# A change to a kernel

A Trainium2 kernel in Tile. Each change is traced through the code before it is run; then its result is given, and at the end why.

## The inputs

From the reference program:

~~~python
D_MODEL = 1024
BATCH = 1
SEQ = 512
DEPTH = 2
N_A_LAYERS = (DEPTH + 1) // 2
N_B_LAYERS = DEPTH - N_A_LAYERS
GDN_HEADS = 8
GDN_HEAD_DIM = 128
GDN_WIDTH = GDN_HEADS * GDN_HEAD_DIM
GDN_CONV = 4
GDN_CHUNK = 64
NSA_HEADS = 16
NSA_GROUPS = 4
NSA_HPG = NSA_HEADS // NSA_GROUPS
NSA_HEAD_DIM = 64
NSA_WIDTH = NSA_HEADS * NSA_HEAD_DIM
CMP_BLOCK = 32
CMP_STRIDE = 16
CMP_HIDDEN = 2 * NSA_HEAD_DIM
SEL_BLOCK = 64
TOP_N = 16
WINDOW = 512
Q_BLOCK = 128
N_BRANCHES = 3
N_KV_PARTS = 2 * N_BRANCHES
REL_BUCKETS = 32
REL_MAX_DIST = 128
MOE_GROUPS = 4
MOE_EXPERTS_PER_GROUP = 4
MOE_EXPERTS = MOE_GROUPS * MOE_EXPERTS_PER_GROUP
MOE_TOP_K = 2
MOE_HIDDEN = 256
DEEPNORM_ALPHA = (2 * DEPTH) ** 0.25
DEEPNORM_BETA = (8 * DEPTH) ** -0.25
LN_EPS = 1e-5
NORM_EPS = 1e-6
NEG_INF = -1e30
CHUNK = 64
EPS = 1e-6
NEG_INF_2 = -1e30
N_BRANCH = 3
BR_WIDTH = 512
SGU_BLOCK = 128
SGU_GROUPS = 8
SGU_GROUP_DIM = BR_WIDTH // SGU_GROUPS
MLA_HEADS = 8
MLA_NOPE = 64
MLA_ROPE = 32
MLA_V = 64
def setup_inputs(seed=0):
    out = dict(first_inputs(seed))
    for name, value in second_inputs(seed + 1).items():
        if name != "x":
            out[name + "_2"] = value
    return out
def setup_inputs(seed=0):
    import zlib
    import numpy as np
    out = dict(_drawn_inputs(seed))
    spreads = {}
    factors = {'gdn_norm_w': 6.586,
     'cmp_k_pos': 8.0,
     'cmp_v_pos': 2.831,
     'moe_b_grp': 3.454,
     'moe_b_rt': 6.01,
     'sgu_ln_b_2': 4.929,
     'mla_q_norm_g_2': 4.828,
     'mla_kv_norm_g_2': 3.101}
    for name, (base, spread) in spreads.items():
        noise = np.random.default_rng([zlib.crc32(name.encode()), seed]).standard_normal(out[name].shape)
        drawn = base * np.exp(spread * noise) if base else spread * noise
        out[name] = jnp.asarray(drawn.astype(out[name].dtype))
    for name, factor in factors.items():
        out[name] = (out[name] * factor).astype(out[name].dtype)
    return out
~~~

## The kernel

This version passes the check below. Parts that the changes do not touch are left out, as marked.

~~~python
import math
from contextlib import ExitStack, contextmanager
import ml_dtypes
import numpy as np
import concourse.bass as bass
import concourse.tile as tile
from concourse import mybir
from concourse._compat import with_exitstack
F32 = mybir.dt.float32
F32R = mybir.dt.float32r
BF = mybir.dt.bfloat16
I32 = mybir.dt.int32
# ... lines 13 to 17 left out
D = 1024
# ... lines 19 to 52 left out
class Net:
    def __init__(self, ctx, tc, I, out, dbg):
# ... lines 55 to 58 left out
        self.lnp = ctx.enter_context(tc.tile_pool(name="lnp", bufs=1))
# ... lines 60 to 186 left out
def gdn(net, xt, aside):
# ... lines 188 to 191 left out
    with ExitStack() as cx:
# ... lines 193 to 217 left out
        with ExitStack() as c1:
# ... lines 219 to 226 left out
            net.split(wabh, wabl, wab)
            XN = p1.tile([128, 32, 64], F32, name="XN")
            A67 = p1.tile([128, 32, 96], F32, name="A67")
            G.memset(XT, 0.0)
            G.memset(XN, 0.0)
            ab = net.psum("br")
            for k in range(8):
                net.mm3(ab[:16], wabh[:, k * 16:k * 16 + 16], wabl[:, k * 16:k * 16 + 16], xh[:, k], xl[:, k],
                        k == 0, k == 7)
            abs_ = p1.tile([16, T], F32, name="abs_")
            V.tensor_copy(abs_, ab[:16])
            tp = net.psum("tp", (128, 4, 128))
            for t in range(NT):
                PE.transpose(tp[:, t, :16], abs_[:, t * 128:t * 128 + 128], net.ident[:16, :16])
            v3 = lambda n: st[n].rearrange("p (t h) -> p t h", h=8)
            bc = lambda a: a.unsqueeze(1).to_broadcast([128, 4, 8])
            V.tensor_tensor(v3("g"), tp[:, :, 0:8], bc(row[:, 128:136]), op=OP.add)
            V.scalar_tensor_tensor(st["t0"], st["g"], -1.0, st["g"], op0=OP.mult, op1=OP.max)
            S.activation(v3("beta"), tp[:, :, 8:16], AF.Tanh, scale=0.5)
            S.activation(st["t0"], st["t0"], AF.Exp, scale=-1.0)
            ea = gp.tile([128, 8], F32, name="ea")
            S.activation(ea, row[:, 136:144], AF.Exp)
            S.activation(st["t0"], st["t0"], AF.Ln, bias=1.0)
            V.tensor_scalar(st["beta"], st["beta"], 0.5, 0.5, op0=OP.mult, op1=OP.add)
            V.scalar_tensor_tensor(st["g"], st["g"], 0.0, st["t0"], op0=OP.max, op1=OP.add)
            V.scalar_tensor_tensor(v3("g"), v3("g"), -1.0, bc(ea), op0=OP.mult, op1=OP.mult)
            gps = net.psum("br")
            PE.matmul(gps[:, :32], lhsT=net.c["triu"], rhs=st["g"], start=True, stop=True)
            V.tensor_copy(st["gc"], gps[:, :32])
            tg = net.psum("tp", (128, 4, 128))
            PE.transpose(tg[:32, 0], st["gc"], net.ident)
            gct = gp.tile([32, 128], F32, name="gct")
            V.tensor_copy(gct, tg[:32, 0])
            nc.scalar.dma_start(gcd.rearrange("t h s -> (t h) s"), gct)
            S.activation(st["eg"], st["gc"], AF.Exp)
            def conv_silu(c, ps, dst, eng):
                acc = pz.tile([128, T], F32, name="acc", tag="acc", bufs=2)
                th = pz.tile([128, T], F32, name="th", tag="th", bufs=2)
                S.activation(acc, ps, AF.Copy, scale=cw[:, c * 4 + 3:c * 4 + 4])
                for j in range(1, 4):
                    V.scalar_tensor_tensor(acc[:, j:], ps[:, :T - j], cw[:, c * 4 + 3 - j:c * 4 + 4 - j],
                                           acc[:, j:], op0=OP.mult, op1=OP.add)
                S.activation(th, acc, AF.Tanh, scale=0.5)
                if eng is V:
                    V.scalar_tensor_tensor(dst, th, 1.0, acc, op0=OP.add, op1=OP.mult)
                else:
                    S.activation(th, th, AF.Copy, bias=1.0)
                    G.tensor_tensor(dst, th, acc, op=OP.mult)
            sq = p1.tile([128, 128], F32, name="sq")
            def inv_norm(i, h, key, out):
                def evac(b, m, tp):
                    for t in range(NT):
                        S.activation(sq, tp[:, t], AF.Square, accum_out=st[key][:, t * 8 + h:t * 8 + h + 1])
                net.transpose_tile(lambda t: kq[:, h, i, t * 128:t * 128 + 128], NT, evac)
                V.tensor_scalar(st["t1"][:, h::8], st[key][:, h::8], 4e-6, None, op0=OP.add)
                net.rpow(out[:, h::8], st["t1"][:, h::8])
            def k_head(h):
                inv_norm(0, h, "ssk", st["abk"])
                c = lambda n: st[n][:, h::8]
                V.scalar_tensor_tensor(c("vb"), c("beta"), 0.5, c("abk"), op0=OP.mult, op1=OP.mult)
                V.tensor_tensor(c("abk"), c("abk"), c("abk"), op=OP.mult)
                V.tensor_tensor(c("abk"), c("abk"), c("beta"), op=OP.mult)
                V.scalar_tensor_tensor(c("nb"), c("abk"), -1.0, c("eg"), op0=OP.mult, op1=OP.mult)
                R = p1.tile([128, NT, 128], F32, name="R", tag="R", bufs=2)
                nc.scalar.dma_start(R, gcd[:, h].partition_broadcast(128))
                d1 = p1.tile([128, NT, 128], F32, name="d1", tag="d1", bufs=2)
                V.tensor_tensor(d1, c("gc").unsqueeze(2).to_broadcast([128, NT, 128]), R, op=OP.subtract)
                G.tensor_tensor(d1, d1, net.c["m_a"].unsqueeze(1).to_broadcast([128, NT, 128]), op=OP.add)
                S.activation(d1, d1, AF.Exp)
                A = p1.tile([128, NT, 128], F32, name="A", tag="A", bufs=2)
                kk = net.psum("br", (128, NT, 128))
                for t in range(NT):
                    ts = slice(t * 128, t * 128 + 128)
                    PE.matmul(kk[:, t], lhsT=kq[:, h, 0, ts], rhs=kq[:, h, 0, ts], start=True, stop=True)
                for t in range(NT):
                    V.scalar_tensor_tensor(A[:, t], kk[:, t], st["abk"][:, t * 8 + h:t * 8 + h + 1], d1[:, t],
                                           op0=OP.mult, op1=OP.mult)
                for b in range(4):
                    s = slice(b * 32, b * 32 + 32)
                    nc.scalar.dma_start(AD[b, :, h].rearrange("t r j -> r t j"), A[s, :, s])
# ... lines 307 to 318 stand in the diff
                V.tensor_scalar(c("rqs"), c("rqs"), 128.0 ** -0.5, None, op0=OP.mult)
                V.scalar_tensor_tensor(c("rq2"), c("rqs"), 1.0 / 128.0, c("rqs"), op0=OP.mult, op1=OP.mult)
# ... lines 321 to 328 stand in the diff
            gate(1)
            AS = p1.tile([128, 32, 32], F32, name="AS")
            nc.scalar.dma_start(AS, AD.rearrange("b t h r j -> (b t h) r j"))
            X = p1.tile([128, 32, 32], F32, name="X")
            G.memset(X, 0.0)
            G.memset(X.rearrange("p r c -> p (r c)")[:, ::33], 1.0)
            tmp = p1.tile([128, 256], F32, name="tmp")
            for j in range(31):
                n, m = 31 - j, j + 1
                tv = tmp[:, :n * m].rearrange("p (n m) -> p n m", m=m)
                V.tensor_tensor(tv, AS[:, j + 1:, j:j + 1].to_broadcast([128, n, m]),
                                X[:, j:j + 1, :m].to_broadcast([128, n, m]), op=OP.mult)
                V.tensor_tensor(X[:, j + 1:, :m], X[:, j + 1:, :m], tv, op=OP.subtract)
            Xt = AS
            V.tensor_copy(Xt, X.rearrange("p r c -> p c r"))
            nc.scalar.dma_start(XD.rearrange("b h r c -> (b h) r c"), X)
            nc.scalar.dma_start(XTD.rearrange("b h r c -> (b h) r c"), Xt)
            for b in range(4):
                s = slice(b * 32, b * 32 + 32)
                nc.scalar.dma_start(XT[s, :, s], XTD[b].rearrange("h r c -> r h c"))
# ... lines 349 to 355 stand in the diff
                p = net.psum("br", (128, 8, 32))
                for h in range(8):
                    th = t * 8 + h
                    for i in range(2):
                        a, b = slice(64 * i, 64 * i + 32), slice(64 * i + 32, 64 * i + 64)
                        PE.matmul(p[a, h], lhsT=A67[b, th, 64:96], rhs=XT[b, th, b], start=True, stop=True)
                for i in range(2):
                    a = slice(64 * i, 64 * i + 32)
                    net.copy(W6[a], p[a])
                p = net.psum("br", (128, 8, 32))
                for h in range(8):
                    th = t * 8 + h
                    for i in range(2):
                        a = slice(64 * i, 64 * i + 32)
                        PE.matmul(p[a, h], lhsT=XN[a, th, 0:32], rhs=W6[a, h], start=True, stop=True)
                    PE.matmul(p[32:64, h], lhsT=W6[0:32, h], rhs=XN[0:32, th, 0:32], start=True, stop=True)
                for i in range(2):
                    a, b = slice(64 * i, 64 * i + 32), slice(64 * i + 32, 64 * i + 64)
                    S.activation(XT[a, hs, b], p[a], AF.Copy, scale=-1.0)
                V.tensor_scalar(XN[32:64, hs, 0:32], p[32:64], -1.0, None, op0=OP.mult)
                W7 = p1.tile([64, 8, 64], F32, name="W7", tag="W7")
                p = net.psum("br", (128, 8, 64))
                for h in range(8):
                    th = t * 8 + h
                    PE.matmul(p[:64, h], lhsT=A67[64:128, th, 0:64], rhs=XT[64:128, th, 64:128], start=True, stop=True)
                net.copy(W7, p[:64])
                p = net.psum("br", (128, 8, 64))
                for h in range(8):
                    th = t * 8 + h
                    PE.matmul(p[:64, h], lhsT=XN[:64, th, 0:64], rhs=W7[:, h], start=True, stop=True)
                S.activation(XT[:64, hs, 64:128], p[:64], AF.Copy, scale=-1.0)
# ... lines 387 to 392 stand in the diff
                        c = st["vb"][:, t * 8 + m:t * 8 + m + 1]
                        if t % 2:
                            S.activation(vs[:, t], tp[:, t], AF.Copy, scale=c)
                        else:
                            V.tensor_scalar(vs[:, t], tp[:, t], c, None, op0=OP.mult)
                net.transpose_tile(lambda t: vt[:, t * 128:t * 128 + 128], NT, evac)
                if m % 2:
# ... lines 400 to 405 stand in the diff
            net.phase(mm=2, tp=2, o=2, br=2)
            p3 = c2.enter_context(tc.tile_pool(name="gdn3", bufs=1))
            def prep(t):
                ts = slice(t * 128, t * 128 + 128)
                hs = slice(t * 8, t * 8 + 8)
                t2 = lambda n: p3.tile([128, 8, 128], F32, name=n, tag=n, bufs=2)
                R = t2("R")
                nc.sync.dma_start(R, gcd[t].rearrange("h s -> (h s)").partition_broadcast(128))
                d2 = t2("d2")
                for h in range(8):
                    V.scalar_tensor_tensor(d2[:, h], R[:, h], st["gc"][:, t * 8 + h:t * 8 + h + 1], net.c["m_b"],
                                           op0=OP.subtract, op1=OP.min)
                S.activation(d2, d2, AF.Exp)
                ek = p3.tile([128, 8], F32, name="ek", tag="ek", bufs=2)
                ed = p3.tile([128, 8], F32, name="ed", tag="ed", bufs=2)
                V.tensor_tensor(ek, R[:, :, 127], st["gc"][:, hs], op=OP.subtract)
                S.activation(ek, ek, AF.Exp)
                S.activation(ed, R[:, :, 127], AF.Exp)
                if t:
                    S.activation(R, R, AF.Exp)
                    V.tensor_tensor(R, kq[:, :, 1, ts], R, op=OP.mult)
                for b in range(2):
                    qk = net.psum("br")
                    for j in range(4):
                        h = b * 4 + j
                        PE.matmul(qk[:, j * 128:j * 128 + 128], lhsT=kq[:, h, 0, ts], rhs=kq[:, h, 1, ts], start=True, stop=True)
                    dv = d2[:, b * 4:b * 4 + 4].rearrange("p h c -> p (h c)")
                    V.tensor_tensor(dv, qk, dv, op=OP.mult)
                kd = None
                if t < NT - 1:
                    kd = t2("kd")
                    def k_evac(b, m, tp):
                        for j in range(m):
                            c = ek[:, b + j:b + j + 1]
                            if j % 2:
                                S.activation(kd[:, b + j], tp[:, j], AF.Copy, scale=c)
                            else:
                                V.tensor_scalar(kd[:, b + j], tp[:, j], c, None, op0=OP.mult)
                    net.transpose_tile(lambda h: kq[:, h, 0, ts], 8, k_evac)
                vp = t2("vp")
                nc.sync.dma_start(vp.rearrange("p h e -> p (h e)"), vd[ts])
                return R, d2, ed, kd, vp
            def state(t, R, d2, ed, kd, vp):
                so = p3.tile([128, 8], F32, name="so", tag="so", bufs=2)
                ops = []
                for b in range(2):
                    hb = slice(b * 4, b * 4 + 4)
                    ts = slice(t * 128, t * 128 + 128)
                    if t:
                        ks = net.psum()
                        for j in range(4):
                            PE.matmul(ks[:, j * 128:j * 128 + 128], lhsT=kq[:, b * 4 + j, 0, ts], rhs=St[:, b * 4 + j], start=True, stop=True)
                        for j in range(4):
                            h = b * 4 + j
                            V.scalar_tensor_tensor(vp[:, h], ks[:, j * 128:j * 128 + 128], st["nb"][:, t * 8 + h:t * 8 + h + 1],
                                                   vp[:, h], op0=OP.mult, op1=OP.add)
                    wp = net.psum()
                    for j in range(4):
                        h = b * 4 + j
                        PE.matmul(wp[:, j * 128:j * 128 + 128], lhsT=XT[:, t * 8 + h], rhs=vp[:, h], start=True, stop=True)
                    ws = p3.tile([128, 4, 128], F32, name="ws", tag="ws", bufs=2)
                    net.copy(ws.rearrange("p h e -> p (h e)"), wp)
                    op_ = net.psum("o", (128, 4, 128))
                    ops.append(op_)
                    for j in range(4):
                        h = b * 4 + j
                        if t:
                            PE.matmul(op_[:, j], lhsT=R[:, h], rhs=St[:, h], start=True, stop=False)
                        PE.matmul(op_[:, j], lhsT=d2[:, h], rhs=ws[:, j], start=not t, stop=True)
                    if t < NT - 1:
                        sp = net.psum("br")
                        for j in range(4):
                            PE.matmul(sp[:, j * 128:j * 128 + 128], lhsT=kd[:, b * 4 + j], rhs=ws[:, j], start=True, stop=True)
                        if t:
                            for j in range(4):
                                h = b * 4 + j
                                V.scalar_tensor_tensor(St[:, h], St[:, h], ed[:, h:h + 1], sp[:, j * 128:j * 128 + 128],
                                                       op0=OP.mult, op1=OP.add)
                        else:
                            net.copy(St[:, hb].rearrange("p h e -> p (h e)"), sp)
                    sq = p3.tile([128, 128], F32, name="sq", tag="sq")
# ... lines 487 to 515 left out
            for t in range(NT):
                ys.append(scaled(t, *state(t, *a)))
# ... lines 518 to 562 left out
def mix_out(net, l, chunks, yh, yl, resid, rp, done):
# ... lines 564 to 566 left out
    for t in range(NT):
        r = rp.tile([128, D], F32, name="r", tag="r", bufs=NT)
        nc.gpsimd.dma_start(r, resid(t))
        rt.append(r)
        stt.append(net.lnp.tile([128, 2, 6], F32, name="bst", tag="bst", bufs=4))
# ... lines 572 to 581 left out
class Moe:
    def __init__(self, net, cx, l):
        self.net, self.l, self.Y = net, l, net.Y
        nc, tc = net.nc, net.tc
        self.mp = mp = cx.enter_context(tc.tile_pool(name="moe", bufs=1))
# ... lines 587 to 603 left out
    def route(self, t, h):
# ... lines 605 to 616 left out
        self.h.append(h)
        if t == NT - 1:
            self.dispatch()
    def dispatch(self):
# ... lines 621 to 624 left out
        def s(*n, d=F32):
            name = f"q{len(self.small)}"
            self.small.append(name)
# ... lines 628 to 774 left out
    def experts(self):
# ... lines 776 to 789 left out
        def up(e, xh, xl, steps):
            pg = net.psum()
            for c in range(4):
# ... lines 793 to 795 left out
                if steps:
                    steps.pop(0)()
# ... lines 798 to 801 left out
        def down(e, hh, hl):
# ... lines 803 to 813 left out
            scat.append(sc)
        n = self.net.I[f"m_w{self.l}"].shape[0]
        with net.longer(*self.places()):
# ... lines 817 to 822 left out
            for e in range(n):
                steps = list(hs[e - 1][2]) if e else []
                if e < n - 1:
                    x.append(operand(e + 1, 8, "xe", self.xr[(e + 1) % XR]))
                    steps += x[e + 1][2]
                rows(e + XR)
                hs.append(up(e, *x[e][:2], steps))
# ... lines 830 to 833 left out
    def combine(self, done):
# ... lines 835 to 839 left out
        for t, r in enumerate(self.h):
            y = []
            for k in range(2):
                y.append(mp.tile([128, D], F32, name="yk", tag=("yo", "hT")[k], bufs=2))
# ... lines 844 to 874 left out
def _prep_nsa(i, a):
# ... lines 876 to 883 left out
    for n in "kv":
        w1.append(i[f"cmp_{n}_w1"].reshape(2, 8, 128, 128).transpose(0, 2, 1, 3).reshape(2, 128, RING))
        w2.append(i[f"cmp_{n}_w2"])
        p = i[f"cmp_{n}_pos"].T
        ps.append(np.concatenate([p, np.concatenate([p[:, 1:], np.zeros((64, 1), p.dtype)], 1)], 0))
# ... lines 889 to 947 left out
def nsa(net, xt):
# ... lines 949 to 952 left out
    with ExitStack() as cx:
# ... lines 954 to 964 left out
        with ExitStack() as c1:
# ... lines 966 to 975 left out
            for i in range(2):
# ... lines 977 to 980 left out
                Xs.append(X)
# ... lines 982 to 1020 left out
            def k_evac(m, ps):
                net.copy(kT[:, m], ps)
                if m % 2:
                    hids.append(compress(m // 2))
# ... lines 1025 to 1037 left out
        with ExitStack() as c2:
            p2 = c2.enter_context(tc.tile_pool(name="nsa2", bufs=1))
            oT = p2.tile([128, 8, T], F32, name="oT")
            def queries(g):
                qs = []
                def evac(m, ps):
                    for u in range(2):
# ... lines 1045 to 1048 left out
                        qs.append(q)
# ... lines 1050 to 1052 left out
            for g in range(4):
                qs = nq
                ks = []
                for i in range(2):
# ... lines 1057 to 1063 left out
                    ks.append((kh, kl))
# ... lines 1065 to 1093 left out
                for pr in range(2):
# ... lines 1095 to 1099 left out
                    for br in range(2):
                        kh, kl = ks[br]
                        PTs = []
                        for u in range(2):
# ... lines 1104 to 1108 left out
                            PTs.append(softmax_t(net, p2, score, tbs[u],
# ... lines 1110 to 1159 left out
class Second:
# ... lines 1161 to 1180 left out
    def run(self, done):
# ... lines 1182 to 1187 left out
        with ExitStack() as cx:
            bp = cx.enter_context(tc.tile_pool(name="sec", bufs=1))
# ... lines 1190 to 1198 left out
            def branch(n, p, y, emit, tag="br"):
                ths = []
                def g_evac(m, ps):
                    th = bp.tile([128, T], F32, name="gth", tag="th", bufs=2)
                    S.activation(th, ps, AF.Tanh, scale=0.5, bias=gb[:, n * 8 + 2 * p + m:n * 8 + 2 * p + m + 1])
                    ths.append(th)
# ... lines 1205 to 1209 left out
            vt = bp.tile([128, NT, T], F32, name="vt", tag="vt")
# ... lines 1211 to 1213 left out
            with ExitStack() as c0:
# ... lines 1215 to 1275 left out
                def keys(m):
# ... lines 1277 to 1285 left out
                    net.copy(vt[:, m], ps)
# ... lines 1287 to 1345 left out
            with ExitStack() as c2:
                ap = c2.enter_context(tc.tile_pool(name="att", bufs=1))
                def pv_pair(PTs, vt, p, i, yf):
                    o = net.psum()
                    for jt in range(NT):
                        for u_ in range(2):
                            h = 2 * p + u_
                            PE.matmul(o[u_ * 64:u_ * 64 + 64, jt * 128:], lhsT=vt[:, jt, h * 64:h * 64 + 64],
# ... lines 1354 to 1360 left out
                def banded(p):
                    ops = []
                    def evac(m, ps):
                        for u_ in range(2):
                            us = slice(u_ * 64, u_ * 64 + 64)
                            if m == 0:
# ... lines 1367 to 1369 left out
                                ops.append(a)
# ... lines 1371 to 1381 left out
                for p in range(4):
                    PTs = []
                    for u_ in range(2):
# ... lines 1385 to 1389 left out
                        PTs.append(softmax_t(net, ap, score, mask, scale=96 ** -0.5))
                    pv_pair(PTs, vt, p, 0, yf)
# ... lines 1392 to 1396 left out
                vt = bp.tile([128, NT, T], F32, name="vt", tag="vt")
                nc.sync.dma_start(vt, vd)
                yf = bp.tile([128, 4, T], F32, name="yf", tag="yf")
                for p in range(4):
# ... lines 1401 to 1403 left out
                    for u_ in range(2):
# ... lines 1405 to 1411 left out
                        PTs.append(softmax_t(net, ap, score, tb))
                    if p < 3:
                        nq = banded(p + 1)
                    pv_pair(PTs, vt, p, 1, yf)
# ... lines 1416 to 1419 left out
            with ExitStack() as c3:
                mp = c3.enter_context(tc.tile_pool(name="mrg", bufs=1))
# ... lines 1422 to 1435 left out
                for t in range(NT):
                    rt.append(mp.tile([128, D], F32, name="r", tag="r", bufs=NT))
                    sst.append(net.lnp.tile([128, 2], F32, name="ss2", tag="ss2", bufs=4))
# ... lines 1439 to 1521 left out
~~~

## The check

Each version is built for the chip and then run in the instruction-level simulator with its race detector on. The run must end, and the outputs must be finite and agree with the reference within bounds. A version can fail by a data race, a semaphore race, a deadlock, NaN or inf, wrong values, a read of memory that it has not written, or a refusal by the build. The simulator fills memory that was never written with NaN and refuses most reads of bytes that still belong to an earlier tile. Tile gives a tile its slot at its first write; tiles of one tag take their slots in the order in which the code first writes them, while other ready work may be reordered; a deadlock over slots is found when the kernel is built.

## Change 1, to the kernel above

~~~diff
--- before.py
+++ after.py
@@ -307,12 +307,15 @@
                 S.copy(A67[64:128, h::8, 0:64], A[64:128, :, 0:64])
                 G.tensor_copy(A67[32:64, h::8, 64:96], A[32:64, :, 0:32])
                 G.tensor_copy(A67[96:128, h::8, 64:96], A[96:128, :, 64:96])
+            late = []
+            def later(f, lag):
+                late.append(f)
+                while len(late) > lag:
+                    late.pop(0)()
             def k_evac(m, ps):
                 conv_silu(m, ps, kq[:, m, 0], V)
-                if m:
-                    k_head(m - 1)
+                later(lambda: k_head(m), 2)
             net.proj_t([w[j] for j in range(8)], xh, xl, k_evac)
-            k_head(7)
             def q_head(h):
                 inv_norm(1, h, "ssq", st["rqs"])
                 c = lambda n: st[n][:, h::8]
@@ -321,8 +324,7 @@
             def q_pairs(a, b):
                 def evac(m, ps):
                     conv_silu(8 + 2 * a + m, ps, kq[:, 2 * a + m, 1], G)
-                    if a + m:
-                        q_head(2 * a + m - 1)
+                    later(lambda: q_head(2 * a + m), 3)
                 net.proj_t([w[8 + j] for j in range(2 * a, 2 * b)], xh, xl, evac)
             q_pairs(0, 1)
             gate(0)
@@ -349,7 +351,6 @@
                 if b < 3:
                     nc.scalar.dma_start(XN[s, :, (b % 2) * 32:(b % 2) * 32 + 32], XD[b].rearrange("h r c -> r h c"))
             q_pairs(1, 4)
-            q_head(7)
             def invert(t):
                 hs = slice(t * 8, t * 8 + 8)
                 W6 = p1.tile([128, 8, 32], F32, name="W6", tag="W6")
@@ -387,6 +388,8 @@
             def v_evac(m, ps):
                 vt = p1.tile([128, T], F32, name="vt", tag="R", bufs=2)
                 conv_silu(16 + m, ps, vt, V)
+                later(lambda: v_head(m, vt), 1)
+            def v_head(m, vt):
                 vs = p1.tile([128, NT, 128], F32, name="vs", tag="d1", bufs=2)
                 def evac(b, n, tp):
                     for t in range(n):
@@ -400,6 +403,7 @@
                     invert(m // 2)
                 nc.scalar.dma_start(vd.rearrange("(t p) c -> p t c", p=128)[:, :, m * 128:m * 128 + 128], vs)
             net.proj_t([w[16 + j] for j in range(8)], xh, xl, v_evac)
+            later(lambda: None, 1)
             gate(2)
             net.dump("kq", kq.rearrange("p a b c -> p (a b c)"))
         with ExitStack() as c2:
~~~

### Trace

1. Hunks in order.
 - Hunk 1 adds the list `late` and `later(f, lag)`. `k_evac` now queues `k_head(m)` at lag 2, and the trailing `k_head(7)` is removed. It touches AD, A67, `st` columns, and tags R, d1 and A.
 - Hunk 2: `q_pairs` queues `q_head(2a+m)` at lag 3 on the same list.
 - Hunk 3: the trailing `q_head(7)` after `q_pairs(1, 4)` is removed.
 - Hunk 4: `v_evac` queues `v_head(m, vt)` at lag 1. `vt` has tag R with bufs=2, and `vs` has tag d1.
 - Hunk 5: `later(lambda: None, 1)` runs after the v projection.

2. Closures. Could a queued lambda see a later `m`? In `k_evac(m, ps)`, `evac(m, ps)` and `v_evac(m, ps)`, `m` is a parameter, so each call has its own cell. `a` is a parameter of `q_pairs`, and `vt` is local to each `v_evac` call. `k_head`, `q_head` and `v_head` are all bound before the first pop that calls them. This closes.

3. The k phase by hand, with lag 2.
 - m=0 leaves [k0], and m=1 leaves [k0,k1].
 - m=2 makes three entries and pops k0.
 - m=4 pops k2.
 - m=7 makes [k5,k6,k7], pops k5 and leaves [k6,k7].
 The old trailing call is gone, so heads 6 and 7 are still not emitted when `net.proj_t` for k returns. `conv_silu` has already filled `kq[:, m, 0]` for all eight, so a later run of k6 or k7 finds its operand written.

4. The first q call, `q_pairs(0, 1)`. The slice is `range(0, 2)`, so two evacuations occur, at lag 3.
 - m=0 appends q0. The list is [k6,k7,q0], length 3, and 3 > 3 is false, so nothing pops.
 - m=1 appends q1. The length is 4, so k6 pops and runs, leaving [k7,q0,q1].
 `k_head(7)` is still waiting when `q_pairs(0, 1)` returns.

5. What comes between that return and `q_pairs(1, 4)`? `gate(0)` follows, then the definition of the next part and `gate(1)`, then `nc.scalar.dma_start(AS, AD.rearrange("b t h r j -> (b t h) r j"))`. The body of `gate` is in left-out lines, but `late` is local to this block and its only visible drain is `later`. None of the printed lines here calls `later`. The AS load reads all of AD: 4 b × 4 t × 8 h = 128 partitions.

6. Who writes AD for h=7? The only printed writer is `nc.scalar.dma_start(AD[b, :, h].rearrange("t r j -> r t j"), A[s, :, s])` inside `k_head(h)`. For h=7 it runs only when k7 pops. The next pop is in `q_pairs(1, 4)`: its m=0 appends q2, giving [k7,q0,q1,q2], length 4, and k7 runs there. That is after the AS load, the 31-step solve and the stores to XD and XTD in code order.

7. Could the scheduler put the k7 store before the AS load? Dependencies follow the access order in the code. The load comes first in program order, so the later store is a write after a read and must follow it. The sixteen rows of AS with h=7 (partitions 7, 15, ..., 127) therefore receive AD bytes that no visible instruction has written. Heads 0 to 6 were written earlier, so the tensor as a whole has had a write; only a slice of it is unwritten. A test asking only whether AD was ever written would not stop it.

8. Following those bytes. Unwritten memory holds NaN. At j=0, n=31 and m=1, so `V.tensor_tensor(tv, AS[:, 1:, 0:1]..., X[:, 0:1, :1]..., op=OP.mult)` gives NaN × 1.0 = NaN on partition 7. Then `V.tensor_tensor(X[:, j + 1:, :m], X[:, j + 1:, :m], tv, op=OP.subtract)` puts NaN in X rows 1 to 31. In the middle trip j=15, n=16 and m=16, and NaN multiplies NaN. At j=30, n=1 and m=31, and the last row is NaN too. `Xt`, XD and XTD carry it into the diagonal blocks of XT and XN for th = t·8+7.

9. Does a later write replace the spoiled blocks? k7 writes AD, A67, its own `st` columns and scratch tiles, but neither XT nor XN. The solve is not repeated, because AS is loaded once. `invert(t)` reads `XT[b, th, b]` and `XN[a, th, 0:32]` with h=7, and `state` uses `lhsT=XT[:, t * 8 + h]` for h=7. NaN therefore reaches `wp`, `ws` and the head-7 output. No printed line clears it.

10. The rest of q. `q_pairs(1, 4)` makes six evacuations, which pop k7, q0, q1, q2, q3 and q4, leaving [q5,q6,q7]. At `v_evac(0)` the lag is 1: four entries pop q5, q6 and q7 and leave [v0]. All q heads are emitted inside the v phase, before `prep` reads `kq[:, h, 1]`. The removed `q_head(7)` thus has a replacement.

11. The v phase. v1 pops v0, and v7 pops v6. Then `later(lambda: None, 1)` makes [v7, None] and pops v7. Only the empty lambda remains, so all `vd` columns are stored.
 Tag R has bufs=2. vt0 and vt1 are live when v0 runs. vt2's first write then needs vt0's slot, whose last reader v0 has already been emitted, so no cycle over slots arises.
 `invert(3)` runs in v7. It reads A67 for h=7, which k7 has written by then; only the solve was early.

12. New engine operands. The heads use the same instructions and shapes as before, only later, so no new legality question arises. A k7 running during q takes R, d1 and A slots whose earlier users have all been emitted.

13. Weighing. The v drain and the q drain close. The k drain does not: on every schedule AS takes head 7 of AD before its writer runs. The underlying fault is a read of unwritten bytes in a partly written DRAM tensor. It should show as NaN at the first solve multiply and onward to the outputs. A report naming the unwritten read itself is the second possibility; wrong finite values would need stale finite bytes in AD. The forecast is failure with NaN.

Verdict before the run: it produces NaN or inf (chance of passing: 3 in 100).

### Result

The version produced NaN or inf.

~~~text
NonfiniteError: AD_176 has 16384 nan elements, 12.5%
~~~

## Trying a fix

Steps 4 to 6 found this fault. AD_176 is the DRAM tensor AD, with 4·4·8·32·32 = 131072 elements; 16384 NaN, or 12.5%, are one head of eight, head 7. The `AS` load precedes `k_head(7)`. Lag 2 for q pops it in time.

~~~diff
--- before.py
+++ after.py
@@ -325,5 +325,5 @@
                 def evac(m, ps):
                     conv_silu(8 + 2 * a + m, ps, kq[:, 2 * a + m, 1], G)
-                    later(lambda: q_head(2 * a + m), 3)
+                    later(lambda: q_head(2 * a + m), 2)
                 net.proj_t([w[8 + j] for j in range(2 * a, 2 * b)], xh, xl, evac)
             q_pairs(0, 1)
~~~

With lag 2, `q_pairs(0, 1)` pops k6 at m=0 and k7 at m=1, leaving [q0,q1], so AD is whole before the `AS` load. The six later q evacuations leave [q6,q7], and `v_evac(0)` pops both. No tile or space is added. The remaining risk is a PSUM fault in the delayed v heads that the NaN hid, and it looks small. Chance of passing: 91 in 100.

The patched version passed the check.

The run confirms that the lower lag cures the fault in the simulator, not run on a chip: all heads of AD are stored before the load, and the feared slip in the delayed v heads did not show. The patch gives up one head of the q deferral. A drain `later(lambda: None, 3)` after `q_pairs(0, 1)` would by count pop k7 before the `AS` load and keep lag 3 from q2 on (not run).

## Why change 1 failed

The rule comes from the code: a load sees only the writes that precede it in code order, so every queued call that fills a part of AD has to be popped before `AS` is loaded. The removed `k_head(7)`, right after the k projection, protected the passing kernel.

A chip would be harmed too: the load still precedes the stores, so head 7 would be solved from whatever AD held before (not run).

The trace in hindsight. The forecast was right, for the right cause. Steps 4 to 6 decided it. One detail of step 5 is false: it puts "the definition of the next part" between `gate(0)` and `gate(1)`, but the printed lines run straight from one to the other; nothing rested on it. Step 13 placed the NaN's first showing at the solve's first multiply, while the message names AD. The pops of step 10 and the sixteen partitions of step 7 agree with the code for the failing version, but step 10's sentence "All q heads are emitted inside the v phase" is false by those same pops: q0 to q4 are emitted in `q_pairs(1, 4)`, and only q5 to q7 in the v phase. In the patched version `q_pairs(1, 4)` pops q0 to q5, and `v_evac(0)` pops q6 and q7.

The result settles step 13's doubt: NaN, reported on AD itself. So the spread through the solve in steps 8 and 9 was not shown by the run. Step 5 left the body of `gate` unseen and rested on `late` being local, which the message and the patched version's pass are consistent with. That pass also bears out steps 10 and 11 as far as the check goes: the late q and v heads brought no second fault.

To carry over. When direct calls are replaced by a lagged queue, count the entries still queued at each point where an instruction outside the queue reads any bytes that a queued call is to write; a read of a whole buffer that the calls fill in parts needs all of them. A removed trailing call needs its queued work popped before that read, not merely somewhere later.
